# A change to a kernel

A Trainium2 kernel in raw Bass. Each change is traced through the code before it is run; then its result is given, and at the end why.

## The inputs

From the reference program:

~~~python
D_MODEL = 1024
BATCH = 1
SEQ = 1024
DEPTH = 1
D_MIX = D_MODEL
D_LRU = D_MIX // 2
LRU_BLOCKS = 8
LRU_BLOCK = D_LRU // LRU_BLOCKS
LRU_C = 8.0
CONV_W = 4
CONV_LEFT = 2
N_ATT_HEADS = 4
D_ATT = D_MIX - D_LRU
HEAD_DV = D_ATT // N_ATT_HEADS
HEAD_DK = HEAD_DV // 2
QK_W = N_ATT_HEADS * 2 * HEAD_DK
D_IN_PROJ = 2 * D_LRU + 2 * QK_W + D_ATT
SPLITS = [D_LRU, 2 * D_LRU, 2 * D_LRU + QK_W, 2 * D_LRU + 2 * QK_W]
N_BUCKETS = 32
MAX_DISTANCE = 128
Q_BLOCK = 128
N_EXPERTS = 16
EC_FACTOR = 2
D_FF_EXPERT = D_MODEL
EPS = 1e-6
D_PLE = 256
D_MIX_2 = 2 * D_MODEL
D_SSM = D_MIX_2 // 2
D_CONF = D_MIX_2 - D_SSM
SSM_HEAD_DIM = 64
SSM_HEADS = D_SSM // SSM_HEAD_DIM
SSM_GROUPS = 2
SSM_HPG = SSM_HEADS // SSM_GROUPS
SSM_STATE = 128
SSM_CONV_K = 4
CHUNK = 128
CONF_K = 31
LN_EPS = 1e-5
RMS_EPS = 1e-5
COLS = (D_SSM,
        D_SSM,
        SSM_GROUPS * SSM_STATE,
        SSM_GROUPS * SSM_STATE,
        SSM_HEADS,
        2 * D_CONF,
        D_CONF)
def setup_inputs(seed=0):
    out = dict(first_inputs(seed))
    for name, value in second_inputs(seed + 1).items():
        if name != "x":
            out[name + "_2"] = value
    return out
def setup_inputs(seed=0):
    import zlib
    import numpy as np
    out = dict(_drawn_inputs(seed))
    spreads = {}
    factors = {'lru_b_a': 2.707,
     'g_q': 8.0,
     'g_k': 8.0,
     'lambda_qk': 4.237,
     'g_attn_out': 6.791,
     'rel_bias': 4.001,
     'g_norm2': 3.363}
    for name, (base, spread) in spreads.items():
        noise = np.random.default_rng([zlib.crc32(name.encode()), seed]).standard_normal(out[name].shape)
        drawn = base * np.exp(spread * noise) if base else spread * noise
        out[name] = jnp.asarray(drawn.astype(out[name].dtype))
    for name, factor in factors.items():
        out[name] = (out[name] * factor).astype(out[name].dtype)
    return out
~~~

## The kernel

This version passes the check below. Parts that the changes do not touch are left out, as marked.

~~~python
import math
import numpy as np
import concourse.bass as bass
from concourse import mybir
from contextlib import ExitStack
F32 = mybir.dt.float32
F32R = mybir.dt.float32r
U32 = mybir.dt.uint32
ALU = mybir.AluOpType
ACT = mybir.ActivationFunctionType
AX = mybir.AxisListType
P = 128
D = 1024
S = 1024
KD = D // P
NT = S // P
HALF = 512
EPS = 1e-6
NLRU = 4
HEADS = 4
DK = 64
NB = 32
NEAR = 3 * P
BIAS_W = (NT - 1) * P + S
# ... lines 25 to 27 left out
SH = 16
HPG = 8
CONF_K = 31
# ... lines 31 to 33 left out
NU = 3
# ... lines 35 to 40 left out
def program(nc, A, one_hot, out):
# ... lines 42 to 50 left out
    def cols(w, c0, n=HALF):
# ... lines 52 to 56 left out
    U_IN = len(units)
# ... lines 58 to 85 left out
    with ctx:
# ... lines 87 to 89 left out
        def sem(name, kept=False):
            s = nc.alloc_semaphore(name=name)
            if not kept:
                first_block_sems.append(s)
            return s
# ... lines 95 to 100 left out
        def rounded(name, first, shape):
            return nc.alloc_sbuf_tensor_at(name, shape, F32R, offset=ARENA + first * 4096)
        ident = sb("ident", [P, P])
# ... lines 104 to 110 left out
        Q = ctx.enter_context(nc.psum_tensor("Q", [P, 8, HALF], F32))
        def tiles(first, count=1, width=1024):
            a = arena[:, first * 1024:first * 1024 + count * width]
            return a.rearrange("p (k n) -> p k n", k=count) if count > 1 else a
        def bank2(pair):
            return Q[:, 2 * pair:2 * pair + 2, :].rearrange("p a b -> p (a b)")
        at = [0]
# ... lines 118 to 142 left out
        eps_col = small_cols(1)
# ... lines 144 to 146 left out
        VROWS = 42
# ... lines 148 to 160 left out
        def v_link(ins):
            counts["v"] += 1
            ins.then_inc(v_done, 1)
            nc.vector.wait_ge(v_done, counts["v"])
# ... lines 165 to 218 left out
        GROUPS = 4
# ... lines 220 to 273 left out
        with nc.Block() as block:
# ... lines 275 to 304 left out
            def _(pool):
                g_link(nc.gpsimd.memset(ones[:], 1.0))
                g_link(nc.gpsimd.affine_select(out=ident[:], in_=ones[:], compare_op=ALU.is_equal, fill=0.0,
                                               base=0, pattern=[[-1, P]], channel_multiplier=1))
                g_link(nc.gpsimd.affine_select(out=tri[:], in_=ones[:], compare_op=ALU.is_ge, fill=0.0,
                                               base=0, pattern=[[1, P]], channel_multiplier=-1))
                nc.gpsimd.memset(eps_col, EPS).then_inc(consts, 1)
# ... lines 312 to 343 left out
            def _(pe):
# ... lines 345 to 361 left out
                nc.tensor.transpose(Q[:, 7, 0:4 * KD], row_stack, ident[0:4 * KD, 0:4 * KD]).then_inc(row_tr, 1)
# ... lines 363 to 366 left out
                pe.wait_ge(group_ready, GROUPS)
# ... lines 368 to 389 left out
        def feature_parts(f):
            s, c0 = (U_IN + f // 4) % NU, P * (f % 4)
# ... lines 392 to 413 left out
        def pair_free(pe, n):
            if n >= 4:
                who = readers[n - 4]
                pe.wait_ge(proj_v if who == "v" else proj_s, readers[:n - 3].count(who))
        with nc.Block() as block:
            @block.sync
            def _(sync):
                sync.wait_ge(h_scaled, KD)
                for d in range(2):
                    for g, name in enumerate(("lru_w_a", "lru_w_x")):
                        for half in range(2):
                            src = A[name][0, d].rearrange("(b two) c n -> two c b n", two=2)[half]
                            sync.dma_start(gate_w[DK * half:DK * half + DK, 2 * d + g], src).then_inc(gate_in, 16)
# ... lines 427 to 431 left out
            def _(pe):
# ... lines 433 to 447 left out
                def gates(j):
                    m, d = divmod(j, 2)
                    pe.wait_ge(xc_ready, m + 1)
                    for g in range(2):
                        n = 5 + 3 * j + g
                        pair_free(pe, n)
                        for half in range(2):
                            for q in range(2):
                                rows = slice(DK * q, DK * q + DK)
# ... lines 457 to 491 left out
            def _(dve):
                def scaled(k):
                    nc.vector.tensor_scalar(h_whole[:, k], hT[:, k], mod_cols[:, KD + k:KD + k + 1],
                                            mod_cols[:, k:k + 1], ALU.mult, ALU.add).then_inc(h_scaled, 1)
# ... lines 496 to 499 left out
                def in_rest(f):
                    dve.wait_ge(in_high_ready, f + 1)
                    src, high, low = feature_parts(f) if f < FEATURES else v_parts(f - FEATURES)
                    nc.vector.tensor_tensor(low, src, high.bitcast(F32), ALU.subtract).then_inc(in_low_ready, 1)
                def copy_x(m):
                    dve.wait_ge(proj_mm, m + 1)
                    nc.vector.tensor_copy(x_lru[:, m, LEFT:LEFT + S], bank2(m)).then_inc(proj_v, 1)
                def conv(m):
                    dve.wait_ge(proj_v, m + 1)
                    for j in range(TAPS):
                        w = conv_w[:, NLRU * j + m:NLRU * j + m + 1]
                        if j == 0:
                            ins = nc.vector.tensor_scalar(xc[:, m], x_lru[:, m, 0:S], w, conv_b[:, m:m + 1],
                                                          ALU.mult, ALU.add)
                        else:
                            ins = nc.vector.scalar_tensor_tensor(xc[:, m], x_lru[:, m, j:j + S], w, xc[:, m],
                                                                 ALU.mult, ALU.add)
# ... lines 517 to 519 left out
                def recurrence(j):
                    m, d = divmod(j, 2)
                    dve.wait_ge(gates_ready, j + 1)
                    dve.wait_ge(xc_ready, m + 1)
                    nc.vector.scalar_tensor_tensor(t_r, t_r, 1.0, t_t, ALU.add, ALU.mult).then_inc(ratio_ready, 1)
# ... lines 525 to 527 left out
                    if d == 0:
                        v_link(nc.vector.tensor_tensor_scan(y_fwd, t_a, t_i, 0.0, ALU.mult, ALU.add))
                    else:
                        v_link(nc.vector.tensor_tensor_scan(t_t[:, ::-1], t_a[:, ::-1], t_i[:, ::-1], 0.0,
                                                            ALU.mult, ALU.add))
                        v_link(nc.vector.tensor_tensor(t_t, y_fwd, t_t, ALU.add))
# ... lines 534 to 553 left out
                v_link(nc.vector.tensor_tensor(m_, m_, p_, ALU.add))
# ... lines 555 to 558 left out
                v_link(nc.vector.memset(x_lru[:, :, LEFT + S:], 0.0))
# ... lines 560 to 580 left out
            def _(act):
                def h_first(k):
                    act.wait_ge(h_scaled, k + 1)
                    nc.scalar.activation(h1_high[:, k], h_whole[:, k], ACT.Copy).then_inc(h1_high_ready, 1)
                def in_first(f):
# ... lines 586 to 594 left out
                    nc.scalar.activation(high, src, ACT.Copy).then_inc(in_high_ready, 1)
                def evacuate(f):
# ... lines 597 to 600 left out
                    else:
                        nc.scalar.activation(qk[:, f - 8], bank2(n % 4), ACT.Copy).then_inc(proj_s, 1)
                def gates(j):
                    m, d = divmod(j, 2)
                    if j:
                        act.wait_ge(v_done, lru_level[j - 1])
                    for g, dst in enumerate((t_r, t_i)):
# ... lines 608 to 610 left out
                        nc.scalar.activation(dst, bank2(n % 4), ACT.Sigmoid, bias=lru_b[:, b0:b0 + 1])\
                            .then_inc(proj_s, 1)
                    act.wait_ge(proj_s, 3 * j + 3)
                    c0 = NLRU * d + m
                    nc.scalar.activation(t_a, t_r, ACT.Exp, scale=c8[:, c0:c0 + 1])
                    nc.scalar.activation(t_t, t_r, ACT.Tanh, scale=c8n[:, c0:c0 + 1])
                    nc.scalar.activation(t_r, t_r, ACT.Exp, scale=c16[:, c0:c0 + 1]).then_inc(gates_ready, 1)
# ... lines 618 to 627 left out
                nc.scalar.activation(e_, e_, ACT.Exp, scale=-1.0).then_inc(lam_exp, 1)
                for f in (5, 6):
                    in_first(f)
                for j in range(STEPS):
# ... lines 632 to 635 left out
                    nc.scalar.activation(t_r, t_r, ACT.Sqrt).then_inc(root_ready, 1)
# ... lines 637 to 643 left out
        hot = tiles(6)[0:NB, 0:HALF]
        table_bc = tiles(7)[0:NB, 0:HEADS * P].rearrange("b (h p) -> b h p", h=HEADS)
        bias_near = [tiles(14 + h // 2)[:, HALF * (h % 2):HALF * (h % 2) + HALF] for h in range(HEADS)]
        bias_all = arena[:, 16 * 1024:16 * 1024 + HEADS * BIAS_W].rearrange("p (h n) -> p h n", h=HEADS)
        hot_in, table_ready = sem("hot_in"), sem("table_ready")
        near_mm, near_ready = sem("near_mm"), sem("near_ready")
# ... lines 650 to 665 stand in the diff
        ylru_high_ready, ylru_low_ready = sem("ylru_high_ready"), sem("ylru_low_ready")
        def y_rest(dve, m):
# ... lines 668 to 675 stand in the diff
        row_mm = sem("row_mm")
        mod_added = sem("mod_added")
        scale_made = sem("scale_made")
        def mod_half(u):
            return mod_rows[u - u % 2][:, HALF * (u % 2):HALF * (u % 2) + HALF]
        with nc.Block() as block:
            @block.sync
            def _(sync):
                sync.dma_start(hot, one_hot).then_inc(hot_in, 16)
                for u in mod_rows:
                    sync.dma_start(mod_rows[u], bc_row(A["b_mod"][0, HALF * u:HALF * u + D], D)).then_inc(mod_in, 16)
                send_units(sync, U_GATE2)
# ... lines 688 to 707 stand in the diff
                pool.wait_ge(bias_sent, 16 * HEADS)
                for h in range(HEADS):
                    skewed = bias_rows[h, P:].rearrange("(p n) -> p n", n=HALF - 1)[:, 0:NEAR]
                    pool.dma_start(bias_all[:, h, 6 * P:6 * P + NEAR], skewed).then_inc(bias_in, 16)
                pool.wait_ge(bias_in, 16 * HEADS)
            @block.tensor
            def _(pe):
# ... lines 715 to 720 left out
                    nc.tensor.matmul(Q[:, 4, :], group_row, part_sb, start=True, stop=True).then_inc(row_mm, 1)
                def next_vector(i):
                    row_product(i)
                    if i < 5:
                        mod_product(pe, unit(pe, U_GATE1 + i + 1), 5)
                def sums(g):
# ... lines 727 to 753 stand in the diff
                    for h in range(HEADS):
                        nc.tensor.matmul(Q[:, h, :], table_bc[:, h], hot, start=True, stop=True).then_inc(near_mm, 1)
                mod_product(pe, unit(pe, U_GATE1), 5)
# ... lines 757 to 772 stand in the diff
                    act.wait_ge(mod_mm, 5 + i)
                    if i:
                        act.wait_ge(row_mm, i)
                    nc.scalar.activation(part_sb, Q[:, 5, :], ACT.Copy).then_inc(part_ready, 1)
                def square(n):
                    if n >= 2:
                        act.wait_ge(sum_mm, n - 1)
# ... lines 780 to 791 stand in the diff
                nc.scalar.activation(lam_pr[:, 2:4], Q[:, 4, 0:2], ACT.Exp).then_inc(lam_e, 1)
# ... lines 793 to 799 stand in the diff
                act.wait_ge(near_mm, HEADS)
                for m in range(2):
                    nc.scalar.activation(y_high[m][:], y_lru[:, m], ACT.Copy).then_inc(ylru_high_ready, 1)
                root(0)
                square(4)
                square(5)
# ... lines 806 to 814 stand in the diff
                part(5)
            @block.vector
            def _(dve):
                def added(i):
                    m = mod_half(4 + i)
                    dve.wait_ge(row_mm, i + 1)
                    nc.vector.tensor_tensor(m, Q[:, 4, :], m, ALU.add).then_inc(mod_added, 1)
                for h in range(HEADS):
                    ins = nc.vector.tensor_scalar_mul(table_bc[:, h], table_h[0:NB, h:h + 1].broadcast_to((NB, P)), -1.0)
                ins.then_inc(table_ready, 1)
                nc.vector.tensor_tensor(lam_pr[0:DK, 0:2], lam_in[0:DK].rearrange("p (a b) -> p a b", b=2)[:, :, 0],
                                        lam_in[0:DK].rearrange("p (a b) -> p a b", b=2)[:, :, 1],
                                        ALU.mult).then_inc(lam_ready, 1)
                nc.vector.tensor_scalar_mul(qk_gain[:, 0:1], qk_gain[:, 0:1], -DK ** -0.5)
# ... lines 829 to 843 stand in the diff
                v_link(nc.vector.tensor_scalar_mul(lam[:, 1:2], lam[:, 0:1], -1.0))
                for h in range(HEADS):
                    dve.wait_ge(near_mm, h + 1)
                    nc.vector.tensor_copy(bias_near[h], Q[:, h, :]).then_inc(near_ready, 1)
                dve.wait_ge(mod_in, 4 * 16)
                added(0)
                for m in range(2):
# ... lines 851 to 870 stand in the diff
        TURNS = HEADS * NT
        score = [[tiles(14), tiles(15)], [tiles(4), tiles(5)], [tiles(2), tiles(3)]]
        wT = [tiles(0).rearrange("p (k n) -> p k n", k=NT), tiles(1).rearrange("p (k n) -> p k n", k=NT)]
        score_mm = sem("score_mm")
        max_ready = sem("max_ready")
# ... lines 876 to 883 left out
        W1_EARLY = rounded("out_high1", 10, [P, KD // 2, HALF])
# ... lines 885 to 889 left out
        def out_first(act, n, k):
            act.wait_ge(w_ready[(U_OUT + n) % NU], unit_level(U_OUT + n))
            src, high, _ = out_parts(n, k)
            nc.scalar.activation(high, src, ACT.Copy).then_inc(out_high_ready, 1)
        def out_rest(dve, n, k):
            dve.wait_ge(out_high_ready, KD * n + k + 1)
            src, high, low = out_parts(n, k)
            nc.vector.tensor_tensor(low, src, high.bitcast(F32), ALU.subtract).then_inc(out_low_ready, 1)
        SPLIT_AT = 20
        with nc.Block() as block:
            @block.tensor
            def _(pe):
                def scores(i):
                    h, t = divmod(i, NT)
                    for j in range(2):
                        if i:
                            pe.wait_ge(max_ready, 2 * (i - 1) + j + 1)
                        rows = slice(DK * j, DK * j + DK)
                        for half in range(2):
                            ins = nc.tensor.matmul(Q[:, 2 * j + half, :], qk[rows, h, P * t:P * t + P],
                                                   qk[rows, 4 + h, HALF * half:HALF * half + HALF],
                                                   start=True, stop=True)
                        ins.then_inc(score_mm, 1)
                def values(i):
                    h, t = divmod(i, NT)
# ... lines 915 to 921 left out
                def turn_weights(i):
# ... lines 923 to 925 left out
                    for k in range(NT):
                        ins = nc.tensor.transpose(Q[:, 4 + k // 4, P * (k % 4):P * (k % 4) + P],
                                                  score[i % 3][0][:, P * k:P * k + P], ident[:])
# ... lines 929 to 938 left out
            def _(dve):
                def maxima(i):
                    h, t = divmod(i, NT)
                    bias = bias_all[:, h, P * (NT - 1 - t):P * (NT - 1 - t) + S]
                    for j in range(2):
# ... lines 944 to 947 left out
                        nc.vector.tensor_tensor_reduce(out=score[i % 3][j], in0=bank2(j), in1=bias, scale=1.0,
                                                       scalar=3.0e38, op0=ALU.add, op1=ALU.min,
                                                       accum_out=nmx[:, c:c + 1]).then_inc(max_ready, 1)
                def weights(i):
# ... lines 952 to 955 left out
                    v_link(nc.vector.reciprocal(rl[:, r:r + 2], lsum[:, c:c + 2]))
# ... lines 957 to 959 left out
                    nc.vector.scalar_tensor_tensor(p0, p1, share, p0, ALU.mult, ALU.add).then_inc(w_row, 1)
# ... lines 961 to 969 left out
            def _(act):
                def evacuate(i):
# ... lines 972 to 974 left out
                    nc.scalar.activation(wT[i % 2], bank2(2).rearrange("p (k n) -> p k n", k=NT), ACT.Copy)\
                        .then_inc(wT_ready, 1)
                def output(i):
                    h, t = divmod(i, NT)
                    act.wait_ge(pv_mm, i + 1)
                    over_sum = rl[:, 2 * (i % 4):2 * (i % 4) + 1]
                    nc.scalar.activation(o_rows[:, h, t], Q[:, 6 + i % 2, 0:P], ACT.Copy, scale=over_sum)
                    if i:
                        act.wait_ge(o_ready, i)
                    nc.scalar.activation(o_square, Q[:, 6 + i % 2, 0:P], ACT.Square, scale=over_sum,
                                         accum_out=o_ssq[:, i:i + 1]).then_inc(o_ready, 1)
                for i in range(TURNS):
                    for j in range(2):
# ... lines 988 to 991 left out
                        nc.scalar.activation(score[i % 3][j], score[i % 3][j], ACT.Exp, bias=nmx[:, c:c + 1], scale=-1.0,
# ... lines 993 to 1035 left out
        with nc.Block() as block:
# ... lines 1037 to 1054 left out
            def _(pe):
# ... lines 1056 to 1132 left out
                nc.tensor.transpose(Q[:, 6, E:2 * E], best_f, ident[0:E, 0:E]).then_inc(top_tr, 1)
            @block.scalar
            def _(act):
                nc.scalar.activation(o_inv, o_ssq, ACT.Sqrt, bias=eps_col, scale=1.0 / P).then_inc(osq_ready, 1)
                for m in range(2, NLRU):
                    nc.scalar.activation(y_high[m][:], y_lru[:, m], ACT.Copy).then_inc(ylru_high_ready, 1)
# ... lines 1139 to 1158 left out
                for i in range(2):
# ... lines 1160 to 1162 left out
                    nc.scalar.activation(late_part, Q[:, 0, :], ACT.Copy).then_inc(part_ready, 1)
# ... lines 1164 to 1173 left out
            def _(dve):
                def add_mix(n, t):
                    i = NT * n + t
                    dve.wait_ge(out_mm, i + 1)
                    half = slice(HALF * n, HALF * n + HALF)
# ... lines 1179 to 1185 left out
                def scale_head(h):
                    nc.vector.tensor_tensor(o_rows[:, h], o_rows[:, h],
                                            o_inv[:, NT * h:NT * h + NT].rearrange("p (t o) -> p t o", o=1)
                                            .broadcast_to((P, NT, P)), ALU.mult).then_inc(att_scaled, 1)
# ... lines 1190 to 1212 left out
                nc.vector.scalar_tensor_tensor(SCALE2, SCALE2, 1.0, gain2, ALU.add, ALU.mult).then_inc(scale_made, 1)
# ... lines 1214 to 1216 left out
                for t in range(NT):
# ... lines 1218 to 1225 left out
                    nc.vector.tensor_tensor(h2[t % 4], h2[t % 4], SHIFT2, ALU.add).then_inc(h2_ready, 1)
# ... lines 1227 to 1231 left out
                nc.vector.tensor_tensor(aff, raw, top.broadcast_to((P, 2, HT, E)), ALU.subtract).then_inc(shifted, 1)
# ... lines 1233 to 1235 left out
                nc.vector.tensor_tensor(aff, aff, total.broadcast_to((P, 2, HT, E)), ALU.mult).then_inc(aff_ready, 1)
# ... lines 1237 to 1251 left out
                nc.vector.tensor_tensor(best_f, best_f, late_f, ALU.add).then_inc(top_ready, 1)
# ... lines 1253 to 1314 left out
        def keep_ple(act, i):
# ... lines 1316 to 1319 left out
            nc.scalar.activation(ple_stage[j], Q[:, ple_bank(i), :], ACT.Copy).then_inc(ple_kept, 1)
            act.wait_ge(ple_kept, i + 1)
            act.dma_start(ple_row(i), ple_stage[j]).then_inc(ple_stored[j], 16)
        def keep_late_ple(act, i):
# ... lines 1324 to 1327 left out
            nc.scalar.activation(ple_stage2[j % PLE_SLOTS2], Q[:, ple_bank(i), :], ACT.Copy).then_inc(ple_kept, 1)
# ... lines 1329 to 1335 left out
        with nc.Block() as block:
# ... lines 1337 to 1430 left out
            def _(act):
                def rounded_turn(dst):
                    return nc.scalar.activation(dst[:], bank2(3).rearrange("p (k n) -> p k n", k=KD), ACT.Copy)
                def high(r, j):
# ... lines 1435 to 1438 left out
                    nc.scalar.activation(split_of(r, j)[0][:], chunk_src(r, j), ACT.Copy).then_inc(high_ready, 1)
# ... lines 1440 to 1477 left out
                for j in range(2):
                    nc.scalar.activation(pT[:, j], bank2(j), ACT.Copy).then_inc(pT_ready, 1)
                act.wait_ge(w_ple_in, 16)
                nc.scalar.activation(w_ple, w_ple_raw, ACT.Copy).then_inc(w_ple_ready, 1)
# ... lines 1482 to 1484 left out
            def _(dve):
                def low(r, j):
                    wh, wl = split_of(r, j)
                    dve.wait_ge(high_ready, nth(r, j) + 1)
                    nc.vector.tensor_tensor(wl[:], chunk_src(r, j), wh[:].bitcast(F32), ALU.subtract).then_inc(low_v, 1)
# ... lines 1490 to 1498 left out
                def hidden(r, first=False):
# ... lines 1500 to 1503 left out
                    for n in range(2):
                        half = slice(HALF * n, HALF * n + HALF)
# ... lines 1506 to 1547 left out
            def _(pool):
# ... lines 1549 to 1554 left out
                def scatter(e):
# ... lines 1556 to 1558 left out
                    nc.gpsimd.indirect_dma_start(
                        out=tokens_acc, out_offset=bass.IndirectOffsetOnAxis(ap=idx[:, e:e + 1], axis=0),
                        in_=y_e, in_offset=None, compute_op=ALU.add).then_inc(y_added, 16)
# ... lines 1562 to 1647 left out
        FOLD = S // GROUPS
# ... lines 1649 to 1654 left out
        def split_of2(i):
            if chunks[i][0] == "dt":
                return dt_w[:], w2_high[i % 2][:, :, 0:SH], w2_high[i % 2][:, :, SH:2 * SH]
            u, c0 = chunk_of(chunks[i])
# ... lines 1659 to 1692 left out
        def send_sums(sync, i):
            rows = cs_rows[HPG * i:HPG * i + HPG].rearrange("(o h) n -> o (h n)", o=1)
            sync.dma_start(cs_bc[i % 3], rows.broadcast_to((P, HPG * P))).then_inc(cs_in[i % 3], 16)
# ... lines 1696 to 1701 left out
        def product2(pe, n, i, k, halves):
            if chunks[i][0] == "dt":
                high, low, rows = w2_high[i % 2][:, :, 0:SH], w2_high[i % 2][:, :, SH:2 * SH], slice(0, SH)
            else:
                u, c0 = chunk_of(chunks[i])
                high, low, rows = w2_high[i % 2][:], ring_low[:, u % NU, :, c0:c0 + P], slice(0, P)
# ... lines 1708 to 1714 left out
        def high_part2(act, i):
# ... lines 1716 to 1721 left out
            nc.scalar.activation(high, src, ACT.Copy).then_inc(split_high, 1)
        def low_part2(dve, i):
            src, high, low = split_of2(i)
            dve.wait_ge(split_high, i + 1)
            nc.vector.tensor_tensor(low, src, high.bitcast(F32), ALU.subtract).then_inc(split_low, 1)
        with nc.Block() as block:
# ... lines 1728 to 1738 left out
            def _(pool):
# ... lines 1740 to 1752 left out
                rows = [(0, A["conf_conv_w_2"][0]), (31, A["conf_conv_b_2"]), (32, A["ssm_conv_w_2"][0]),
# ... lines 1754 to 1781 left out
            def _(pe):
# ... lines 1783 to 1808 left out
                for m in range(12):
                    bank, c0 = 5 + 2 * (m // 6), VROWS * (m % 6)
# ... lines 1811 to 1814 left out
            def _(dve):
                def low_part(t):
                    dve.wait_ge(emb_T, t + 1)
                    cols_t = slice(P * t, P * t + P)
                    nc.vector.tensor_tensor(hT_low[:, :, cols_t], bank2(t % 2).rearrange("p (k n) -> p k n", k=KD),
                                            hT_high[:, :, cols_t].bitcast(F32), ALU.subtract).then_inc(emb_T_low, 1)
# ... lines 1821 to 1832 left out
                for t in range(NT):
# ... lines 1834 to 1840 left out
                    nc.vector.scalar_tensor_tensor(xt[t], xt[t], rstd[:, t:t + 1], emb_b,
                                                   ALU.mult, ALU.add).then_inc(emb_ready, 1)
# ... lines 1843 to 1853 left out
        with nc.Block() as block:
# ... lines 1855 to 1874 left out
            def _(pe):
                def spread(n):
                    for g in range(GROUPS):
                        c0 = FOLD * (g % 2)
                        ins = nc.tensor.matmul(Q[:, 2 * pair_of(n) + g // 2, c0:c0 + FOLD],
                                               ident[:, 32 * g:32 * g + 1].broadcast_to((P, P)), folded,
                                               start=True, stop=True)
                    return ins
                for n, (kind, m) in enumerate(order):
# ... lines 1884 to 1904 left out
                    if kind == "mean":
                        pe.wait_ge(in2_s, s_level["mean", 0])
                        spread(n).then_inc(in2_mm, 1)
# ... lines 1908 to 1912 left out
                    for k in range(KD):
                        if (kind, m) == ("z", 6) and k == SPREAD_AT:
                            pe.wait_ge(rs_ready, 1)
                            spread(place["var", 1]).then_inc(in2_mm, 1)
# ... lines 1917 to 1919 left out
            def _(act):
# ... lines 1921 to 1928 left out
                def conf_silu(k):
                    act.wait_ge(conf_scaled, k + 1)
                    nc.scalar.activation(conf[:, k], conf[:, k], ACT.Silu, bias=vecs[:, k, 38:39],
                                         scale=vecs[:, k, 37:38]).then_inc(conf_act, 1)
                nc.scalar.activation(dt_cols[:, 1:2], dt_cols[:, 1:2], ACT.Exp).then_inc(rate_ready, 1)
                for todo, what in act_list:
                    if todo == "high":
                        if what >= AHEAD:
                            high_part2(act, what)
                        if what == DT_AT + 3:
                            act.wait_ge(dt_folded, 16 * NT)
                            s_link(nc.scalar.activation(dt_e, dt_f, ACT.Abs))
                            nc.scalar.activation(dt_e, dt_e, ACT.Exp, scale=-1.0).then_inc(dt_exp, 1)
                        if what == DT_AT + 4:
                            act.wait_ge(seg_shift, 1)
                            nc.scalar.activation(dt_q, dt_q, ACT.Exp, scale=-1.0).then_inc(seg_e, 1)
# ... lines 1945 to 1976 left out
                    elif kind in ("mean", "var") and m == 0:
                        func, bias, scale = (ACT.Copy, 0.0, 1.0) if kind == "mean" else (ACT.Sqrt, eps5_col, 1.0 / D)
# ... lines 1979 to 1993 left out
            def _(dve):
# ... lines 1995 to 2006 left out
                def gated_value(what):
# ... lines 2008 to 2010 left out
                    nc.vector.scalar_tensor_tensor(u_sb[:, m % U_HELD], bank2(pair_of(n)), vecs[:, m, 40:41],
                                                   sig, ALU.add, ALU.mult).then_inc(in2_v, 1)
# ... lines 2013 to 2046 left out
                for p, what in enumerate(chunks):
# ... lines 2048 to 2071 left out
                    count = max(0, min(left // 100, values * CONF_K - taps_done[0]))
# ... lines 2073 to 2076 left out
                for k in range(KD):
                    nc.vector.scalar_tensor_tensor(conf[:, k], bank2(pair_of(n)), -1.0 / D, conf[:, k],
                                                   ALU.mult, ALU.add).then_inc(centred, 1)
# ... lines 2080 to 2084 left out
                nc.vector.reciprocal(folded, folded).then_inc(rs_ready, 1)
# ... lines 2086 to 2094 left out
        with nc.Block() as block:
# ... lines 2096 to 2160 left out
            def _(act):
                nc.scalar.activation(grown, keep[:, P:2 * P], ACT.Exp).then_inc(grown_ready, 1)
                for i in range(STEPS):
# ... lines 2164 to 2177 left out
                    nc.scalar.activation(decayed[i % 3], decayed[i % 3], ACT.Exp, scale=-1.0).then_inc(decay_ready, 1)
                    if g == 0:
# ... lines 2180 to 2182 left out
                        nc.scalar.activation(turned[c % 2], Q[:, 2, 0:256], ACT.Copy).then_inc(turned_ready, 1)
# ... lines 2184 to 2188 left out
            def _(dve):
# ... lines 2190 to 2232 left out
                def carried(i):
                    dve.wait_ge(from_mm, i - 1)
                    per_head = grown[:, HPG * i:HPG * i + HPG].rearrange("p (h o) -> p h o", o=1)
                    nc.vector.tensor_tensor(from_state[i % 2].rearrange("p (h n) -> p h n", h=HPG),
                                            Q[:, FROM_BANKS[i % 2], :].rearrange("p (h n) -> p h n", h=HPG),
                                            per_head.broadcast_to((P, HPG, DK)), ALU.mult).then_inc(from_ready, 1)
                def update(i):
                    c, g = divmod(i, 2)
                    if c < NT - 1:
# ... lines 2242 to 2246 left out
                        nc.vector.tensor_tensor(sg, sg, Q[:, STATE_BANK, :], ALU.add).then_inc(state_ready, 1)
# ... lines 2248 to 2307 left out
        def root_2(act, t):
            act.wait_ge(var2, t + 1)
            nc.scalar.activation(rstd[:, t:t + 1], mv[:, 1:2], ACT.Sqrt, bias=eps5_col).then_inc(root2_, 1)
        with nc.Block() as block:
            @block.sync
            def _(sync):
# ... lines 2314 to 2320 left out
                rows_of = h_emb.rearrange("(t p) d -> p t d", p=P)
                sync.wait_ge(ysum_ready, 2)
                for t in (0, 4):
                    sync.dma_start(res[:, t:t + 3], rows_of[:, t:t + 3]).then_inc(res_in[0], 16)
                sync.wait_ge(ysum_mm, 1)
                for t in (3, 7):
                    sync.dma_start(res[:, t], rows_of[:, t]).then_inc(res_in[1], 16)
# ... lines 2328 to 2343 left out
            def _(pool):
                for s in range(1, 6):
                    slot = home_of(U_OUT2 + s)
                    for k in range(KD):
                        src, low, high = ring[slot][:, k], ring_low[:, slot, k], unit_high[s % 2][:, k].bitcast(F32)
                        pool.wait_ge(unit_high_ready, KD * s + k + 1)
                        nc.gpsimd.tensor_tensor(low, src, high, ALU.subtract).then_inc(unit_low_ready, 1)
# ... lines 2351 to 2407 left out
            def _(act):
                def unit_high_part(s):
# ... lines 2410 to 2414 left out
                    if s in (2, 3):
                        for k in range(KD):
                            ins = nc.scalar.activation(ring[slot][:, k], ring[slot][:, k], ACT.Copy,
                                                       scale=vecs[:, k, 39:40])
# ... lines 2419 to 2443 left out
                for t in range(NT):
                    act.wait_ge(var1, t + 1)
                    nc.scalar.activation(rstd[:, t:t + 1], mv[:, 1:2], ACT.Sqrt, bias=eps5_col).then_inc(root1, 1)
# ... lines 2447 to 2461 left out
            def _(dve):
# ... lines 2463 to 2472 left out
                def first_low(k):
                    dve.wait_ge(unit_high_ready, k + 1)
                    slot = home_of(U_OUT2)
                    nc.vector.tensor_tensor(ring_low[:, slot, k], ring[slot][:, k], unit_high[0][:, k].bitcast(F32),
                                            ALU.subtract).then_inc(first_low_ready, 1)
# ... lines 2478 to 2491 left out
                def y_low_part(t):
                    dve.wait_ge(y_high_ready, t + 1)
                    nc.vector.tensor_tensor(y_low[:, :, tile_cols(t)], y_ssm[:, :, tile_cols(t)],
                                            y_high[:, :, tile_cols(t)].bitcast(F32), ALU.subtract).then_inc(y_low_ready, 1)
# ... lines 2496 to 2519 left out
                for s in range(2):
                    for t in range(NT):
                        i, half = NT * s + t, slice(HALF * s, HALF * s + HALF)
# ... lines 2523 to 2532 left out
                    if s == 0:
                        dve.wait_ge(yroot_ready, 1)
                        nc.vector.reciprocal(y_rs, y_rs).then_inc(y_scaled, 1)
                y_low_part(NT - 1)
                dve.wait_ge(y_scaled, 1)
                for i, (s, t) in enumerate(y_order):
                    half = slice(HALF * (s - 2), HALF * (s - 2) + HALF)
                    for g in range(2):
# ... lines 2541 to 2543 left out
                        nc.vector.scalar_tensor_tensor(res[:, t, half], Q[:, 4 + j % 4, :],
                                                       y_rs[:, NT * g + t:NT * g + t + 1], res[:, t, half],
                                                       ALU.mult, ALU.add).then_inc(res_part, 1)
# ... lines 2547 to 2556 left out
                for i, (n, t) in enumerate(g_order):
                    half, g = slice(HALF * n, HALF * n + HALF), gate_sb[i % 2][:, 0:HALF]
# ... lines 2559 to 2600 left out
~~~

## The check

Each version is built for the chip and then run in the instruction-level simulator with its race detector on. The run must end, and the outputs must be finite and agree with the reference within bounds. A version can fail by a data race, a semaphore race, a deadlock, NaN or inf, wrong values, a read of memory that it has not written, or a refusal by the build. The simulator fills memory that was never written with NaN and refuses most reads of bytes that still belong to an earlier tile.

## Change 1, to the kernel above

~~~diff
--- before.py
+++ after.py
@@ -650,16 +650,14 @@
         bias_sent, bias_in = sem("bias_sent"), sem("bias_in")
         lam_ready, lam_mm, lam_e = sem("lam_ready"), sem("lam_mm"), sem("lam_e")
         sq_ready, sum_mm, root_q, qk_normed = sem("sq_ready"), sem("sum_mm"), sem("root_q"), sem("qk_normed")
-        VECS = 2 * HEADS
-        qk_sum = tiles(5)[:, 0:HEADS * VECS].rearrange("p (b r) -> p b r", b=HEADS)
+        SUM_ROWS = 4 * HEADS
+        FOLD = S // GROUPS
+        qk_sum = tiles(5)[:, 0:HEADS * 32].rearrange("p (b r) -> p b r", b=HEADS)
+        odd, sign = tiles(5)[:, HEADS * 32:HEADS * 32 + 1], tiles(5)[:, HEADS * 32 + 1:HEADS * 32 + 2]
         spread_whole = tiles(4)[:, 0:HALF]
         qk_spread = rounded("qk_spread", 4, [P, 2, HEADS, P])[:, 1]
-        qk_parts = rounded("qk_parts", 3, [P, S])
+        qk_parts = rounded("qk_parts", 3, [P, 2, 2, FOLD])
         sum_bank = (6, 2)
-        def rows_of(g):
-            return slice(DK * g, DK * g + VECS)
-        def rest_of(g):
-            return slice(DK * g + 32, DK * g + 32 + VECS)
         parts_high, parts_low, mask_ready = sem("parts_high"), sem("parts_low"), sem("mask_ready")
         y_high = [rounded(f"ylru_high{m}", t, [P, S]) for m, t in enumerate((6, 7, 8, 9))]
         y_low = rounded("ylru_low", 34, [P, NLRU, S])
@@ -668,8 +666,10 @@
             dve.wait_ge(ylru_high_ready, m + 1)
             nc.vector.tensor_tensor(y_low[:, m], y_lru[:, m], y_high[m][:].bitcast(F32), ALU.subtract)\
                 .then_inc(ylru_low_ready, 1)
-        qk_rows = tiles(2)
+        qk_rows = tiles(2)[:, 0:2 * FOLD].rearrange("p (g n) -> p g n", g=2)
+        qk_odd = tiles(2)[:, 2 * FOLD:].rearrange("p (g n) -> p g n", g=2)
         masks, rows_inv, spread_mm = sem("masks"), sem("rows_inv"), sem("spread_mm")
+        odd_ready = sem("odd_ready")
         part_sb = tiles(5)[:, HALF:]
         gain2_in = sem("gain2_in")
         part_ready = sem("part_ready")
@@ -688,20 +688,22 @@
             @block.gpsimd
             def _(pool):
                 def choose(a, base, pattern, per_row):
-                    ins = nc.gpsimd.affine_select(out=a, in_=a, compare_op=ALU.is_equal, fill=0.0, base=base,
+                    ins = nc.gpsimd.affine_select(out=a, in_=a, compare_op=ALU.is_ge, fill=0.0, base=base,
                                                   pattern=pattern, channel_multiplier=per_row)
                     ins.then_inc(masks, 1)
                     made.append(1)
                     pool.wait_ge(masks, len(made))
+                def choose_pair(a, base, pattern, per_row):
+                    choose(a, base, pattern, per_row)
+                    choose(a, 1 - base, [[-step, count] for step, count in pattern], -per_row)
                 made = []
                 g_link(nc.gpsimd.memset(qk_sum, 1.0))
                 g_link(nc.gpsimd.memset(spread_whole, 1.0))
-                choose(qk_sum[0:DK], 0, [[-2, HEADS], [1, VECS]], 0)
-                choose(qk_sum[DK:P], -1, [[-2, HEADS], [1, VECS]], 0)
+                choose_pair(qk_sum[0:DK], 0, [[-4, HEADS], [1, 32]], 0)
+                choose_pair(qk_sum[DK:P], -2, [[-4, HEADS], [1, 32]], 0)
                 for g in range(4):
-                    choose(spread_whole[32 * g:32 * g + 32].rearrange("r (b two p) -> r b two p", b=HEADS, two=2), 0,
-                           [[-2, HEADS], [-1, 2], [0, DK]], 1)
-                nc.gpsimd.memset(qk_parts[:].bitcast(F32), 0.0).then_inc(masks, 1)
+                    choose_pair(spread_whole[32 * g:32 * g + 32].rearrange("r (b two p) -> r b two p", b=HEADS, two=2),
+                                0, [[-4, HEADS], [-2, 2], [0, DK]], 1)
                 for h in range(HEADS):
                     pool.wait_ge(near_ready, h + 1)
                     pool.dma_start(bias_rows[h].rearrange("(p n) -> p n", p=P), bias_near[h]).then_inc(bias_sent, 16)
@@ -727,27 +729,25 @@
                     for b in range(HEADS):
                         n = HEADS * g + b
                         pe.wait_ge(sq_ready, n + 1)
-                        for half in range(2):
-                            ins = nc.tensor.matmul(Q[rows_of(g), sum_bank[g] + half, :], qk_sum[:, b],
-                                                   tiles(n % 2)[:, HALF * half:HALF * half + HALF],
+                        for q in range(GROUPS):
+                            ins = nc.tensor.matmul(Q[32 * q:32 * q + 32, sum_bank[g], 0:FOLD], qk_sum[:, b],
+                                                   tiles(n % 2)[:, FOLD * q:FOLD * q + FOLD],
                                                    start=b == 0, stop=b == HEADS - 1)
                         ins.then_inc(sum_mm, 1)
                         if b % 2:
                             next_vector(2 * g + b // 2)
                         if n == 1:
                             near()
-                def spread(g):
+                def spread(n):
+                    g, b = divmod(n, HEADS)
                     pe.wait_ge(parts_low, g + 1)
-                    span = slice(DK * g, DK * g + 32 + VECS)
-                    for b in range(HEADS):
-                        n = HEADS * g + b
-                        if n >= 2:
-                            pe.wait_ge(qk_normed, n - 1)
-                        for half in range(2):
-                            ins = nc.tensor.matmul(Q[:, 6 * (n % 2) + half, :], qk_spread[span, b],
-                                                   qk_parts[span, HALF * half:HALF * half + HALF],
-                                                   start=True, stop=True)
-                        ins.then_inc(spread_mm, 1)
+                    if n >= 2:
+                        pe.wait_ge(qk_normed, n - 1)
+                    for q in (0, 2, 1, 3):
+                        rows, c0 = slice(32 * q, 32 * q + SUM_ROWS), FOLD * (q % 2)
+                        ins = nc.tensor.matmul(Q[:, 6 * (n % 2) + q // 2, c0:c0 + FOLD], qk_spread[rows, b],
+                                               qk_parts[rows, 0, g], start=True, stop=True)
+                    ins.then_inc(spread_mm, 1)
                 def near():
                     pe.wait_ge(hot_in, 16)
                     pe.wait_ge(table_ready, 1)
@@ -757,16 +757,19 @@
                 pe.wait_ge(lam_ready, 1)
                 nc.tensor.matmul(Q[:, 4, 0:2], ones[0:DK, :], lam_pr[0:DK, 0:2], start=True, stop=True)\
                     .then_inc(lam_mm, 1)
-                pe.wait_ge(masks, 2)
+                pe.wait_ge(masks, 4)
                 sums(0)
                 pe.wait_ge(near_ready, HEADS)
                 sums(1)
+                pe.wait_ge(mask_ready, 1)
+                for n in range(2):
+                    spread(n)
                 next_vector(4)
-                pe.wait_ge(masks, 7)
-                pe.wait_ge(mask_ready, 1)
-                spread(0)
+                for n in range(2, HEADS):
+                    spread(n)
                 row_product(5)
-                spread(1)
+                for n in range(HEADS, 2 * HEADS):
+                    spread(n)
             @block.scalar
             def _(act):
                 def part(i):
@@ -780,12 +783,11 @@
                     nc.scalar.activation(tiles(n % 2), qk[:, n], ACT.Square).then_inc(sq_ready, 1)
                 def root(g):
                     act.wait_ge(sum_mm, HEADS * (g + 1))
-                    nc.scalar.activation(qk_rows[rows_of(g)],
-                                         Q[rows_of(g), sum_bank[g]:sum_bank[g] + 2, :].rearrange("p a b -> p (a b)"),
-                                         ACT.Sqrt, bias=eps_col[rows_of(g)], scale=1.0 / DK).then_inc(root_q, 1)
+                    nc.scalar.activation(qk_rows[:, g], Q[:, sum_bank[g], 0:FOLD], ACT.Sqrt, bias=eps_col,
+                                         scale=1.0 / DK).then_inc(root_q, 1)
                 def high_rows(g):
                     act.wait_ge(rows_inv, g + 1)
-                    nc.scalar.activation(qk_parts[rows_of(g)], qk_rows[rows_of(g)], ACT.Copy).then_inc(parts_high, 1)
+                    nc.scalar.activation(qk_parts[:, 1, g], qk_rows[:, g], ACT.Copy).then_inc(parts_high, 1)
                 square(0)
                 square(1)
                 act.wait_ge(lam_mm, 1)
@@ -793,7 +795,7 @@
                 part(0)
                 square(2)
                 square(3)
-                act.wait_ge(masks, 6)
+                act.wait_ge(masks, 12)
                 nc.scalar.activation(qk_spread, spread_whole.rearrange("r (b p) -> r b p", b=HEADS), ACT.Copy)\
                     .then_inc(mask_ready, 1)
                 part(1)
@@ -806,9 +808,8 @@
                 part(2)
                 square(6)
                 square(7)
-                act.wait_ge(masks, 7)
+                part(3)
                 high_rows(0)
-                part(3)
                 root(1)
                 part(4)
                 high_rows(1)
@@ -829,15 +830,25 @@
                 v_link(nc.vector.tensor_scalar_mul(go_col, go_col, 1.0 - LAM_INIT))
                 def invert(g):
                     dve.wait_ge(root_q, g + 1)
-                    nc.vector.reciprocal(qk_rows[rows_of(g)], qk_rows[rows_of(g)]).then_inc(rows_inv, 1)
-                def low_rows(g):
+                    nc.vector.reciprocal(qk_rows[:, g], qk_rows[:, g]).then_inc(rows_inv, 1)
+                    dve.wait_ge(rows_inv, g + 1)
+                    nc.vector.tensor_scalar_mul(qk_odd[:, g], qk_rows[:, g], odd).then_inc(odd_ready, 1)
+                def parts(g):
+                    dve.wait_ge(odd_ready, g + 1)
                     dve.wait_ge(parts_high, g + 1)
-                    nc.vector.tensor_tensor(qk_parts[rest_of(g)], qk_rows[rows_of(g)],
-                                            qk_parts[rows_of(g)].bitcast(F32), ALU.subtract).then_inc(parts_low, 1)
+                    nc.vector.scalar_tensor_tensor(qk_parts[:, 0, g], qk_parts[:, 1, g].bitcast(F32), sign,
+                                                   qk_odd[:, g], ALU.mult, ALU.add).then_inc(parts_low, 1)
+                def far(h):
+                    nc.vector.tensor_copy(bias_all[:, h, 0:6 * P], bias_near[h][:, 0:1].broadcast_to((P, 6 * P)))
+                    nc.vector.tensor_copy(bias_all[:, h, 6 * P + NEAR:],
+                                          bias_near[h][:, HALF - 1:HALF].broadcast_to((P, 6 * P)))
                 def norm(n):
                     dve.wait_ge(spread_mm, n + 1)
                     nc.vector.scalar_tensor_tensor(qk[:, n], qk[:, n], qk_gain[:, n // HEADS:n // HEADS + 1],
                                                    bank2(3 * (n % 2)), ALU.mult, ALU.mult).then_inc(qk_normed, 1)
+                v_link(nc.vector.tensor_reduce(odd, ident[:].rearrange("p (q two) -> p two q", two=2)[:, 1],
+                                               mybir.AxisListType.X, ALU.add))
+                v_link(nc.vector.tensor_scalar(sign, odd, -2.0, 1.0, ALU.mult, ALU.add))
                 dve.wait_ge(lam_e, 1)
                 v_link(nc.vector.tensor_tensor(lam[:, 0:1], lam_pr[:, 2:3], lam_pr[:, 3:4], ALU.subtract))
                 v_link(nc.vector.tensor_scalar_add(lam[:, 0:1], lam[:, 0:1], LAM_INIT))
@@ -851,20 +862,21 @@
                     y_rest(dve, m)
                 added(1)
                 invert(0)
+                parts(0)
+                dve.wait_ge(near_ready, HEADS)
+                for h in range(2):
+                    far(h)
                 added(2)
-                low_rows(0)
-                dve.wait_ge(near_ready, HEADS)
-                for h in range(HEADS):
-                    nc.vector.tensor_copy(bias_all[:, h, 0:6 * P], bias_near[h][:, 0:1].broadcast_to((P, 6 * P)))
-                    nc.vector.tensor_copy(bias_all[:, h, 6 * P + NEAR:],
-                                          bias_near[h][:, HALF - 1:HALF].broadcast_to((P, 6 * P)))
+                invert(1)
+                parts(1)
+                for h in range(2, HEADS):
+                    far(h)
                 added(3)
-                invert(1)
+                norm(0)
+                norm(1)
                 added(4)
-                norm(0)
-                low_rows(1)
-                for n in range(1, HEADS):
-                    norm(n)
+                norm(2)
+                norm(3)
                 added(5)
                 for n in range(HEADS, 2 * HEADS):
                     norm(n)
~~~

### Trace

1. The hunks, in order.
 - Names: `SUM_ROWS` = 16 and `FOLD` = 256. `qk_sum` is tile 5 columns 0 to 127 as [P,4,32]. `odd` and `sign` are columns 128 and 129. `qk_parts` becomes [P,2,2,256] in tile 3. `rows_of` and `rest_of` go.
 - `qk_rows` and the new `qk_odd` are the two halves of tile 2. `odd_ready` is new.
 - Pool: masks are made with pairs of `is_ge` selects. The zeroing of `qk_parts` is removed.
 - PE: `sums` writes four 32-row strips in bank 6 or 2. `spread(n)` handles one vector with K=16 from four row starts. The tail is reordered.
 - ACT: `root` and `high_rows` cover 128 partitions and 256 columns. `masks` is awaited at 12, and `part(3)` moves ahead of `high_rows(0)`.
 - DVE: `odd` and `sign` are built, `parts` replaces `low_rows`, `far` is split, and the tail is reordered.

2. Sizes. `qk_parts` is 2·2·256·4 = 4096 bytes, exactly one tile. `qk_rows` takes 0:512 of tile 2 and `qk_odd` takes 512:1024, each [P,2,256]. `odd` at column 128 starts after `qk_sum` ends at 128, and `part_sb` starts at 512. `qk_spread` stays in the second half of tile 4, beside `spread_whole`. These overlays are disjoint.

3. Do the masks select the right rows? For `qk_sum[0:DK]`, the first select keeps r - 4b >= 0. The second has base 1 and pattern `[[4, 4], [-1, 32]]`, so it keeps r <= 4b+1. The lower 64 partitions therefore feed rows 4b and 4b+1. With base -2 the second base is 3, so the upper half feeds rows 4b+2 and 4b+3. For b=3 the last row is 15, inside 16. For `spread_whole`, r - 4b - 2·two >= 0 and 1 + 4b + 2·two - r >= 0 keep rows 4b+2two and its successor. The `[0, DK]` dimension negates to 0. The selection is correct.

4. Mask counts: two pairs on `qk_sum` give 4, and four pairs on `spread_whole` give 8, total 12. PE waits for 4 before `sums(0)`. ACT waits for 12 before rounding `qk_spread`. Each in-place select is followed by `pool.wait_ge(masks, len(made))`. PE reaches the rounded spread only after `pe.wait_ge(mask_ready, 1)`. Removing `masks, 7` goes with the removed memset.

5. Was that memset still needed? `sums` writes M=32 rows at 0, 32, 64 and 96, so all 128 partitions of bank 6 (g=0) and 2 (g=1), columns 0:256, are written. `root` reads exactly these. Zero rows 16 to 31 of a strip give sqrt(1e-6), whose reciprocal is 1000 and finite. `high_rows` writes `qk_parts[:, 1, g]` and `parts` writes `qk_parts[:, 0, g]` on every partition. PE reads only index 0. No unwritten byte is read, and both writers produce F32R output.

6. Accumulation: at b=0 four matmuls use `start=True` in one bank. Could q=1 clear q=0? The Trainium skill on PSUM limits clearing to the bank times the quadrants written, and each output is one quadrant. For b=1 to 3 each strip adds to its own sum. Different column tiles may share a bank on disjoint partitions.

7. Values: `odd` sums identity columns 1,3,...,127, giving 1 on odd partitions and 0 on even ones. `sign` is then -1 or +1. Both writes are inside `v_link`, so the later scalar reads are ordered. On an even row the result is high·1 + 0 = high. On an odd row it is -high + inverse = remainder. Even and odd rows carry the same sum, so the spread adds high and remainder. Strip q holds tokens 256q onward; `q // 2` and `FOLD * (q % 2)` put q=1 at bank 0 column 256 and q=2 at bank 1 column 0. The order matches `bank2`.

8. Data order: `invert` increments `rows_inv`, waits for it, then writes `qk_odd` and increments `odd_ready`. `parts` waits for both `odd_ready` and `parts_high`. ACT waits for `rows_inv` before reading `qk_rows`. PE waits for `parts_low`. Every producer is awaited.

9. Banks against readers. `spread(0)` writes 0 and 1, which DVE copied under `near_ready` >= 4. `spread(1)` writes 6 and 7, whose old sum was read by `root(0)`; `parts_low` >= 1 follows `rows_inv` >= 1, which follows `root_q` >= 1. `root(1)` reads bank 2, which no spread writes. `spread(2)` waits for `qk_normed` >= 1 and `spread(7)` for 6, so the same pair has been drained. Each `spread_mm` increment rides on the fourth matmul, and the skill's TensorE page says matmuls complete in program order.

10. Row tiles within one `spread`: q=0 at rows 0:16 and q=1 at rows 32:48 both write bank 6(n%2), all partitions, columns 0:256 and 256:512. Could they collide? The same PSUM page says different row tiles may not access one bank at once. Only one matmul, q=2 to the other bank, stands between them, and no semaphore does. On silicon this is a real exposure. Whether the simulator models overlap of two writes issued by the same engine is not shown by the printed lines. The bytes are disjoint and nothing accumulates, so the in-order values are right. This remains the open risk.

11. Deadlock, first trips. PE does `sums(0)` with `next_vector(0)` and `next_vector(1)`; ACT gives `part(0)`, `part(1)`; DVE gives `added(0)`, `added(1)`. ACT then does `root(0)` at `sum_mm` 4, squares 4 and 5, and `part(2)` at `mod_mm` 7 and `row_mm` 2. PE's `next_vector(2)` gives `row_mm` 3 and `mod_mm` 8. Squares 6 and 7 need `sum_mm` 5 and 6, so ACT finishes `part(3)` and then `high_rows(0)`, for which `invert(0)` already ran. The waits inside `row_product` are left out; even if it needs the previous `mod_added`, `added(1)` precedes `invert(0)`.

12. Deadlock, middle. DVE passes `parts(0)`, two `far` calls and `added(2)` at `row_mm` 3. PE's `next_vector(3)` can then give `row_mm` 4 and `mod_mm` 9. ACT runs `root(1)` at `sum_mm` 8, `part(4)` and `high_rows(1)`. DVE has done `invert(1)` and gets `parts(1)`, then `added(3)`. None of this needs the PE past `next_vector(3)`.

13. Deadlock, last. PE issues spreads 0 and 1 before `next_vector(4)`; DVE has `added(3)`, norms 0 and 1, then `added(4)` at `row_mm` 5. Spreads 2 and 3 need `qk_normed` 1 and 2. `row_product(5)` needs at most `part(5)` and `added(4)`, both reachable. DVE's norms 2 and 3 need `spread_mm` 3 and 4, issued before it. Spread 4 then waits for `qk_normed` 3 and `parts_low` 2. The chain drains through norm 7.

14. Remaining operands: PSUM output starts at 0, 32, 64 and 96, and the 16-row operands start at the same positions, all positions the TensorE page names. `far` writes 0:768 and 1152:1920, disjoint from the DMA's 768:1152, after `near_ready` >= 4. Vector instructions here read at most one PSUM tensor. Inputs and outputs start at partition 0.

15. Weighing: masks, values, counts and waits all close. The riskiest access is the same-bank pair q=0, q=1 from different row tiles; `for q in (0, 2, 1, 3):` only separates them, while `ins.then_inc(spread_mm, 1)` with `dve.wait_ge(spread_mm, n + 1)` closes it toward the reader. If anything fails, a bank conflict there would be first. The forecast is a pass.

Verdict before the run: it passes the check (chance of passing: 75 in 100).

### Result

The version failed with a data race.

~~~text
PsumBankConflict: PSUM bank conflict (core 0): PE WRITE(Q) and the earlier PE WRITE(Q) both use PSUM bank 0, partitions 0-31, and nothing orders them: the earlier instruction is PE instruction #1219 and engine PE is only synchronized with PE instructions through #1201. PSUM collision: two Tensor Engine matmuls from different row tiles (stationary operands at SBUF partitions 0 and 32, tiling mode 32x128) write the same PSUM bank quadrant (partitions 0-127 and 0-127) without ordering. The PE array runs different row tiles of one tiling mode concurrently; on trn2 this is NRT error 1004 (PSUM_COLLISION) at 4 or more fp32 columns per matmul and silently wrong sums at 1-2 columns.
Prior Instruction I-2157 :  PE Matmult wait:S[parts_low]>=1 out=[dt.float32@Q_set:[[4096, 128], [1, 256]]] in=[dt.float32r@qk_parts_1978_set:[[1024, 16], [1, 256]], dt.float32r@qk_spread_1977_set+512:[[1024, 16], [1, 128]]] start_tensor_calc=True stop_tensor_calc=True tile_size=(32, 128) tile_position=(0, 0) 
Current Instruction I-2159 :  PE Matmult out=[dt.float32@Q_set+256:[[4096, 128], [1, 256]]] in=[dt.float32r@qk_parts_1978_set+32768:[[1024, 16], [1, 256]], dt.float32r@qk_spread_1977_set+33280:[[1024, 16], [1, 128]]] start_tensor_calc=True stop_tensor_calc=True tile_size=(32, 128) tile_position=(32, 0) 
~~~

## Trying a fix

Step 10 names this fault. In `spread(0)`, q=0 (position (0, 0)) and q=1 ((32, 0)) write bank 0 with only q=2 between and no wait; q=2 and q=3 do likewise in bank 1. Each second matmul needs its bank's first completed; reusing `spread_mm` needs no further semaphore.

~~~diff
--- before.py
+++ after.py
@@ -745,4 +745,7 @@
                         pe.wait_ge(qk_normed, n - 1)
                     for q in (0, 2, 1, 3):
+                        if q == 1:
+                            ins.then_inc(spread_mm, 1)
+                            pe.wait_ge(spread_mm, 2 * n + 1)
                         rows, c0 = slice(32 * q, 32 * q + SUM_ROWS), FOLD * (q % 2)
                         ins = nc.tensor.matmul(Q[:, 6 * (n % 2) + q // 2, c0:c0 + FOLD], qk_spread[rows, b],
@@ -844,5 +847,5 @@
                                           bias_near[h][:, HALF - 1:HALF].broadcast_to((P, 6 * P)))
                 def norm(n):
-                    dve.wait_ge(spread_mm, n + 1)
+                    dve.wait_ge(spread_mm, 2 * n + 2)
                     nc.vector.scalar_tensor_tensor(qk[:, n], qk[:, n], qk_gain[:, n // HEADS:n // HEADS + 1],
                                                    bank2(3 * (n % 2)), ALU.mult, ALU.mult).then_inc(qk_normed, 1)
~~~

The increment on q=2 also covers q=0, because matmuls complete in program order, so q=1 and q=3 start after both banks' first writes. Each `spread(n)` moves `spread_mm` from 2n to 2n+2, and `norm(n)` waits for the latter. The awaited increment is already issued, so it adds no deadlock. A left-out reader of `spread_mm` or a later hidden fault is the remaining risk; `sums` uses column tiles over all 128 rows and lacks this conflict. Chance of passing: 87 in 100.

The patched version passed the check.

The pass confirms that `pe.wait_ge(spread_mm, 2 * n + 1)` orders both bank pairs and that the doubled counts agree; the patched version was not run on a chip. The patch cures the fault and keeps the four strips. It gives up the overlap of q=0 and q=2 with q=1 and q=3. Waiting on q=2 also holds q=1 behind a matmul in another bank, slightly more order than q=1 needs.

## Why change 1 failed

The Trainium skill's PSUM page decides the case: two TensorE writes from different row tiles of one tiling mode into one bank and quadrant must be ordered, and disjoint columns do not help. Before the change, `spread(g)` took one `span` of 40 rows from a single start partition, one matmul per bank, and the `qk_normed` wait ordered the reuse of a bank pair.

The trace in hindsight. The forecast was wrong. Step 10 found the exact pair and cited the rule. It then set the hazard aside because the printed lines did not show whether the simulator models two writes of one engine. The check fails a version for a data race, and the PSUM page calls such a pair a collision. Together with the absent wait, that pointed to a failure.

Step 10's "the in-order values are right" holds for matmuls that run in order, but these row tiles can run concurrently, so it does not answer the hazard. Step 15 is false where it says that the waits all close. Its remark that `spread_mm` closes the access toward the reader is true, but an increment after q=3 alone orders nothing between the writes. Program-order completion, used in step 9, supports that reader; by itself it does not order these two writes, but it does once the PE also waits between them, as the patched version does.

No step asked what protected the earlier kernel's `spread(g)`.

To carry over. When a change splits a matmul into pieces of one tiling mode whose operands start at different 32-partition row positions, check that no two unordered pieces write the same PSUM bank and quadrant, even at disjoint columns. A semaphore on the last piece, or one matmul to another bank in between, does not order them.
